# A change to a kernel

A Trainium2 kernel in raw Bass. Each change is traced through the code before it is run; then its result is given, and at the end why.

## The inputs

From the reference program:

~~~python
D_MODEL = 2048
BATCH = 1
SEQ = 512
DEPTH = 1
CHUNK = 64
Q_BLOCK = 128
SB_HEADS = 8
SB_HEAD_DIM = 128
SB_WIDTH = SB_HEADS * SB_HEAD_DIM
SA_HEADS = 8
SA_HEAD_DIM = 128
SA_WIDTH = SA_HEADS * SA_HEAD_DIM
IDX_HEADS = 16
IDX_DIM = 64
TOPK_MAX = 256
RMS_EPS = 1e-6
IN_WIDTH = 4 * SB_WIDTH + 4 * SA_WIDTH + IDX_HEADS * IDX_DIM + IDX_DIM + IDX_HEADS + 2 * D_MODEL
kernel_name = "hybrid_stickbreak_dsa_gated_block"
_drawn_inputs = setup_inputs
def setup_inputs(seed: int = 0) -> dict:
    key = jax.random.key(seed)
    ks = jax.random.split(key, 7)
    x = jax.random.normal(ks[0], (BATCH, SEQ, D_MODEL), jnp.float32)
    norm_gain = 1.0 + 0.01 * jax.random.normal(ks[1], (DEPTH, D_MODEL), jnp.float32)
    w_in = jax.random.normal(ks[2], (DEPTH, D_MODEL, IN_WIDTH), jnp.float32) * D_MODEL ** -0.5
    w_branch_sb = jax.random.normal(ks[3], (DEPTH, SB_WIDTH, D_MODEL), jnp.float32) * SB_WIDTH ** -0.5
    w_branch_sa = jax.random.normal(ks[4], (DEPTH, SA_WIDTH, D_MODEL), jnp.float32) * SA_WIDTH ** -0.5
    w_out = jax.random.normal(ks[5], (DEPTH, D_MODEL, D_MODEL), jnp.float32) * D_MODEL ** -0.5
    final_norm_gain = 1.0 + 0.01 * jax.random.normal(ks[6], (D_MODEL,), jnp.float32)
    return {"x": x, "norm_gain": norm_gain, "w_in": w_in, "w_branch_sb": w_branch_sb,
            "w_branch_sa": w_branch_sa, "w_out": w_out, "final_norm_gain": final_norm_gain}
def setup_inputs(seed=0):
    import zlib
    import numpy as np
    out = dict(_drawn_inputs(seed))
    spreads = {}
    factors = {'norm_gain': 3.462, 'final_norm_gain': 5.574}
    for name, (base, spread) in spreads.items():
        noise = np.random.default_rng([zlib.crc32(name.encode()), seed]).standard_normal(out[name].shape)
        drawn = base * np.exp(spread * noise) if base else spread * noise
        out[name] = __import__('jax').numpy.asarray(drawn.astype(out[name].dtype))
    for name, factor in factors.items():
        out[name] = (out[name] * factor).astype(out[name].dtype)
    return out
~~~

## The kernel

This version passes the check below. Parts that the changes do not touch are left out, as marked.

~~~python
from contextlib import ExitStack
import concourse.bass as bass
from concourse import mybir
D_MODEL, SEQ = 2048, 512
HEADS, HD = 8, 128
IDX_HEADS, IDX_DIM = 16, 64
TOPK = min(256, SEQ // 4)
EPS = 1e-6
P = 128
QT = SEQ // P
KT = D_MODEL // P
CW = 512
NS = KT // 2
RING = 4
LEAD = 2
BIG = 1e30
HIDDEN, TAKEN = -3.0e38, -3.4e38
COL_SB = 0
COL_QIX = 8 * HEADS * HD
COL_KIX = COL_QIX + IDX_HEADS * IDX_DIM
KW = IDX_DIM + IDX_HEADS
COL_GATE = COL_KIX + KW
C_QIX, C_SB, C_SA, C_GATE, C_BRANCH, C_OUT, C_END = 0, 2, 10, 18, 26, 30, 34
# ... lines 24 to 29 left out
TRI = sum(WK)
SMALL = 1024
def build(nc, x, norm_gain, w_in, w_branch_sb, w_branch_sa, w_out, final_gain, out):
    F, R, I = mybir.dt.float32, mybir.dt.float32r, mybir.dt.int32
    ALU, ACT, AX = mybir.AluOpType, mybir.ActivationFunctionType, mybir.AxisListType
    ds = bass.ds
    place = {}
    def at(name, shape, dt, offset):
        return nc.alloc_sbuf_tensor_at(name, [P] + shape, dt, offset=offset)
    top = [(nc.sbuf_base + 31) // 32 * 32]
    def region(name, size):
        place[name] = top[0]
        top[0] += size
        return place[name]
    TILE = 4 * SEQ
# ... lines 45 to 50 left out
    work = region("work", 11 * TILE + 2 * 4 * TRI)
# ... lines 52 to 56 left out
    u_hi = at("u_hi", [KT, SEQ], R, place["u_hi"])
    u_lo = at("u_lo", [KT, SEQ], R, place["u_lo"])
    hres = at("hres", [QT, D_MODEL], F, place["u_hi"])
    area = at("area", [32, SEQ], F, place["area"])
    area_r = at("area_r", [32, SEQ], R, place["area"])
    xs = at("xs", [QT, D_MODEL], F, place["area"])
    stage = at("stage", [2, 2, CW], F, place["stage"])
    w_hi = at("w_hi", [RING, 2, CW], R, place["w_hi"])
    w_lo = at("w_lo", [RING, 2, CW], R, place["w_lo"])
# ... lines 66 to 70 left out
    w2 = work + 6 * TILE + 8 * TRI
    full = at("full", [2, SEQ], F, w2)
    eb = at("eb", [2, SEQ], F, w2 + 2 * TILE)
    og = at("og", [SEQ], F, w2 + 4 * TILE)
    ixw = at("ixw", [KT, KW], F, work + 6 * TILE)
    ixw_hi = at("ixw_hi", [KT, KW], R, work + 6 * TILE + 4 * KT * KW)
    ixw_lo = at("ixw_lo", [KT, KW], R, work + 6 * TILE + 8 * KT * KW)
# ... lines 78 to 83 stand in the diff
    relu = at("relu", [2, SEQ], F, work + 8 * TILE)
    score = at("score", [2, SEQ], F, work + 10 * TILE)
    dist_i = at("dist_i", [TRI], I, work + 3 * TILE)
    o_first = at("o_first", [4, SEQ], F, w2)
    o_in = at("o_in", [8, SEQ], F, work)
    mix = at("mix", [QT, SEQ], F, work + 8 * TILE)
    mix_sa = at("mix_sa", [SEQ], F, work + 12 * TILE)
# ... lines 91 to 96 left out
    far = at("far", [TRI], F, place["far"])
    ident = at("ident", [P], F, place["const"])
    big_ident = at("big_ident", [P], R, place["const"] + 4 * P)
    neg_tri = at("neg_tri", [P], R, place["const"] + 8 * P)
    neg_one = at("neg_one", [P], R, place["const"] + 12 * P)
    before = at("before", [P], F, place["const"] + 16 * P)
# ... lines 103 to 111 left out
    wix = small("wix", [QT, IDX_HEADS])
    gain = small("gain", [KT])
    top8 = small("top8", [8])
    ss, var, root, rinv, tmp, rstd = [small(n, [QT]) for n in ("ss", "var", "root", "rinv", "tmp", "rstd")]
    nmax, psum_p, pinv = [small(n, [QT]) for n in ("nmax", "psum_p", "pinv")]
    slope = small("slope", [HEADS])
    ssq = small("ssq", [QT, 4])
    early = small("early", [QT])
# ... lines 120 to 151 stand in the diff
    z_done, e_step, e_ready, sp_step, sp_ready = sem("z_done"), sem("e_step"), sem("e_ready"), sem("sp_step"), sem("sp_ready")
    sp_hi, sp_lo, c_done = sem("sp_hi"), sem("sp_lo"), sem("c_done")
    w_full, w_low, av_done = sem("w_full"), sem("w_low"), sem("av_done")
    gate_exp, silu_step, o_ready, o_stored = sem("gate_exp"), sem("silu_step"), sem("o_ready"), sem("o_stored")
    lg_ready, max_ready, p_exp, inv_ready, p_ready = sem("lg_ready"), sem("max_ready"), sem("p_exp"), sem("inv_ready"), sem("p_ready")
    pt_done, pt_hi = sem("pt_done"), sem("pt_hi")
    sigmoid_ready = sem("sigmoid_ready")
    o_loaded = [sem(f"o_loaded{i}") for i in range(4)]
    o_first_hi, o_hi, o_lo = sem("o_first_hi"), sem("o_hi"), sem("o_lo")
    branch_sa_done, attn_free, mix_ready, mix_hi, mix_lo = (
        sem("branch_sa_done"), sem("attn_free"), sem("mix_ready"), sem("mix_hi"), sem("mix_lo"))
    res_loaded, fgain_loaded, h_ready, sq_done, y_stored = (
        sem("res_loaded"), sem("fgain_loaded"), sem("h_ready"), sem("sq_done"), sem("y_stored"))
    y_ready = [sem(f"y_ready{i}") for i in range(4)]
    Y_CUTS = (0, 768, 1280, 1536, D_MODEL)
    def y_part(i, part):
        return hg_last[:, i, :] if part == 3 else hres[:, i, Y_CUTS[part]:Y_CUTS[part + 1]]
    early_step, fin_step = sem("early_step"), sem("fin_step")
    hg_ready, last_done = sem("hg_ready"), sem("last_done")
    SCALE = float(HD) ** -0.5
    HALVES = (slice(0, IDX_DIM), slice(IDX_DIM, P))
    def returned(t):
        return o_first[:, t, :] if t < 4 else o_in[:, (t - 4) % 8, :]
    def bank_done(eng, c, e, strips=NS, done=proj_done, m=None):
        if e < 3:
            eng.wait_ge(done, (c if m is None else m) * 3 + (e + 1))
        else:
            eng.wait_ge(strip_used, c * NS + strips)
    SA_LOOPS = ((0, 4), (4, 6), (6, HEADS))
    V_LOOP = 4
    block = nc.Block()
# ... lines 183 to 199 stand in the diff
                               else source(s)[:, :, col:col + CW])
            def rows(w):
# ... lines 202 to 209 stand in the diff
                load_chunk(c, rows(win), c * CW + (COL_GATE - C_GATE * CW))
            with sp.Fori(C_BRANCH, C_OUT) as c:
                load_chunk(c, branch_rows, c * CW - C_BRANCH * CW)
            with sp.Fori(C_OUT, C_END) as c:
                load_chunk(c, rows(wout), c * CW - C_OUT * CW)
            for i in range(QT):
                for part in (0, 1):
                    cols = slice(Y_CUTS[part], Y_CUTS[part + 1])
                    sp.wait_ge(y_ready[part], i + 1)
                    sp.dma_start(out_rows[i][:, cols], hres[:, i, cols]).then_inc(y_stored, 16)
            sp.wait_ge(y_stored, 16 * 4 * QT)
        @block.gpsimd
        def _(pool):
            g = nc.gpsimd
            g.memset(ident[:, :], 0.0).then_inc(consts, 1)
# ... lines 225 to 227 left out
            pool.wait_ge(consts, 4)
            g.affine_select(out=ident[:, :], in_=ident[:, :], compare_op=ALU.not_equal, fill=1.0,
                            base=0, pattern=[[-1, P]], channel_multiplier=1).then_inc(masks, 1)
            g.affine_select(out=before[:, :], in_=before[:, :], compare_op=ALU.is_gt, fill=0.0,
# ... lines 232 to 238 stand in the diff
            pool.wait_ge(consts, 5)
            pool.nop(nofuse=True).then_inc(og_free, 1)
            def store_head(hh):
                pool.wait_ge(o_ready, hh + 1)
# ... lines 243 to 258 left out
            pool.wait_ge(strip_used, NS * C_OUT)
# ... lines 260 to 263 left out
        def _(act):
            A = nc.scalar.activation
            def split_hi(c, s):
                act.wait_ge(strip_loaded[s % 2], c * (16 * NS // 2) + 16 * (s // 2 + 1))
                if not (isinstance(c, int) and NS * c + s < RING):
                    act.wait_ge(strip_used, c * NS + (s - RING + 1))
                A(w_hi[:, s % RING, :, :], stage[:, s % 2, :, :], ACT.Copy).then_inc(strip_hi, 1)
            def chunk(c, steps=()):
                for s in range(NS):
                    split_hi(c, s + LEAD)
                    if s < len(steps) and steps[s]:
                        steps[s]()
            def apart():
                act.nop(nofuse=True)
            def evacuate(c, dst):
                for e in range(4):
                    bank_done(act, c, e)
                    apart()
                    A(dst(e), proj[e][:, :], ACT.Copy).then_inc(proj_free, 1)
            def evacuate_rows(c, dst):
                for i in range(QT):
                    bank_done(act, c, i)
# ... lines 286 to 343 stand in the diff
                        A(area_r[rows_, 16 + 8 * c + 2 * e + par, :], proj[e][rows_, :],
                          ACT.Copy).then_inc(qix_hi_ready, 1)
            def relu_step(qi, s):
                def f():
                    for h in (2 * s, 2 * s + 1):
                        n = IDX_HEADS * (qi - 1) + h
                        act.wait_ge(dots_done, n + 1)
                        if n >= 2:
                            act.wait_ge(relu_used, n - 1)
                        A(relu[:, n % 2, 0:WQ[qi]], attn[h % 4][:, 0:WQ[qi]], ACT.Relu).then_inc(relu_ready, 1)
# ... lines 354 to 366 left out
            def stage_qk(hh, q_slot, k_slot):
                def f():
                    act.wait_ge(strip_used, hh * NS + (NS * C_SA - NS + 3))
                    apart()
                    A(qh[:, :], area[:, ds(q_slot, 1), :], ACT.Copy, scale=SCALE).then_inc(qk_hi, 1)
                    A(kh[:, :], area[:, ds(k_slot, 1), :], ACT.Copy).then_inc(qk_hi, 1)
# ... lines 373 to 433 left out
            def sa_steps(n, slot):
# ... lines 435 to 440 left out
                def turned_high(i):
                    if i == 0:
                        act.wait_ge(pt_done, n * 4 + 4)
                    A(x_hi[:, OK[i]:OK[i] + WK[i]], attn[i][:, 0:WK[i]], ACT.Copy).then_inc(pt_hi, 1)
# ... lines 445 to 464 left out
                def f():
                    for t in ts:
                        if t % 4 == 0:
                            act.wait_ge(o_loaded[t // 4], 16)
                        if t == 4:
                            act.wait_ge(strip_used, NS * C_BRANCH)
                        A(u_hi[:, t, :], returned(t), ACT.Copy).then_inc(o_hi, 1)
                return f
            def sigmoid_steps(c):
                def f(e):
                    def g():
                        t = area[:, 8 * (c - C_BRANCH) + 2 * e:8 * (c - C_BRANCH) + 2 * e + 2, :] \
                            if isinstance(c, int) else area[:, ds(c * 8 + (2 * e - 8 * C_BRANCH), 2), :]
                        A(t, t, ACT.Sigmoid).then_inc(sigmoid_ready, 1)
                    return g
# ... lines 480 to 515 left out
            for i in range(QT):
# ... lines 517 to 524 left out
                for part in (2, 3):
                    cols = slice(Y_CUTS[part], Y_CUTS[part + 1])
# ... lines 527 to 529 left out
        def _(dve):
            V = nc.vector
            def split_lo(c, s):
                dve.wait_ge(strip_hi, c * NS + (s + 1))
                V.tensor_tensor(w_lo[:, s % RING, :, :], stage[:, s % 2, :, :],
                                w_hi[:, s % RING, :, :].bitcast(F), ALU.subtract).then_inc(strip_lo, 1)
            def chunk(c, steps=()):
                for s in range(NS):
                    split_lo(c, s + LEAD)
                    if s < len(steps) and steps[s]:
                        steps[s]()
            def rsqrt(cols, k, first, between=()):
                between = list(between)
                def step(ins):
                    ins.then_inc(norm_step, 1)
                    if between:
                        between.pop(0)()
                v_, r_, t_, y_, s_ = (t[:, cols] for t in (var, root, tmp, rinv, ss))
                step(V.tensor_scalar(v_, s_, 1.0 / D_MODEL, EPS, ALU.mult, ALU.add))
                dve.wait_ge(rooted, k)
                step(V.reciprocal(y_, r_))
                dve.wait_ge(norm_step, first + 2)
                step(V.tensor_tensor(t_, y_, y_, ALU.mult))
                dve.wait_ge(norm_step, first + 3)
                step(V.tensor_tensor(t_, t_, v_, ALU.mult))
                dve.wait_ge(norm_step, first + 4)
                step(V.tensor_scalar(t_, t_, -0.5, 1.5, ALU.mult, ALU.add))
                dve.wait_ge(norm_step, first + 5)
                step(V.tensor_tensor(rstd[:, cols], y_, t_, ALU.mult))
            V.memset(blank[:, :].bitcast(F), 0.0).then_inc(blank_ready, 1)
            for h in range(HEADS):
                V.memset(slope[:, h:h + 1], -(2.0 ** (-8.0 * (h + 1) / HEADS)))
            dve.wait_ge(masks, 3)
# ... lines 563 to 622 stand in the diff
                        h = 16 + 8 * c + 2 * e + par
                        m = V.tensor_tensor(area_r[HALVES[1 - par], h, :], proj[e][rows_, :],
                                            area_r[rows_, h, :].bitcast(F), ALU.subtract)
                    m.then_inc(proj_free, 1)
            def score_step(qi, s):
                w = WQ[qi]
                acc = score[:, qi % 2, 0:w]
                for h in (2 * s, 2 * s + 1):
                    n = IDX_HEADS * (qi - 1) + h
# ... lines 632 to 638 stand in the diff
                        dve.wait_ge(relu_used, n)
                        V.scalar_tensor_tensor(acc, relu[:, n % 2, 0:w], wix[:, qi, h:h + 1], acc,
                                               ALU.mult, ALU.add).then_inc(relu_used, 1)
                if s == NS - 1:
                    dve.wait_ge(relu_used, IDX_HEADS * qi)
# ... lines 644 to 646 left out
            def pick_round(qi, r):
# ... lines 648 to 654 left out
                if r == ROUNDS - 1:
                    dve.wait_ge(pick_step, base + 2)
                    V.tensor_scalar(acc, acc, TAKEN, BIG, ALU.not_equal, ALU.mult).then_inc(pick_step, 1)
                    dve.wait_ge(pick_step, base + 3)
                    t = far[:, OQ[qi]:OQ[qi] + w]
                    V.tensor_tensor(t, t, acc, ALU.add).then_inc(far_ready, 1)
# ... lines 661 to 663 left out
                    def f():
                        if qi >= 2:
                            for r in range(ROUNDS // NS):
                                pick_round(qi - 1, ROUNDS // NS * s + r)
                        if qi < QT:
                            score_step(qi, s)
# ... lines 670 to 674 left out
                def f():
                    dve.wait_ge(qk_hi, hh * 2 + 2)
                    V.scalar_tensor_tensor(ql[:, :], area[:, ds(q_slot, 1), :], SCALE, qh[:, :].bitcast(F),
                                           ALU.mult, ALU.subtract).then_inc(qk_lo, 1)
                    V.tensor_tensor(kl[:, :], area[:, ds(k_slot, 1), :], kh[:, :].bitcast(F),
                                    ALU.subtract).then_inc(qk_lo, 1)
# ... lines 681 to 738 left out
            def sa_steps(n, slot):
# ... lines 740 to 754 left out
                def turned_low(i):
                    dve.wait_ge(pt_hi, n * 4 + i + 1)
                    V.tensor_tensor(x_lo[:, OK[i]:OK[i] + WK[i]], attn[i][:, 0:WK[i]],
                                    x_hi[:, OK[i]:OK[i] + WK[i]].bitcast(F), ALU.subtract).then_inc(w_low, 1)
# ... lines 759 to 782 left out
                def f():
                    for t in ts:
                        dve.wait_ge(o_hi, t - 3)
                        V.tensor_tensor(u_lo[:, t, :], returned(t), u_hi[:, t, :].bitcast(F),
                                        ALU.subtract).then_inc(o_lo, 1)
# ... lines 788 to 794 left out
                def f():
                    for e in range(4):
                        bank_done(dve, c, e, strips=NS // 2)
                        dve.wait_ge(sigmoid_ready, m * 4 + e + 1)
                        V.tensor_tensor(mix[:, e, :], proj[e][:, :], area[:, slot_of(c, e, 0), :],
                                        ALU.mult).then_inc(proj_free, 1)
# ... lines 801 to 831 left out
            def residual(c, tiles=range(QT), done=bank_done):
# ... lines 833 to 838 left out
                for i in tiles:
                    t = hres[:, i, sl]
                    dve.wait_ge(sq_done, m * 4 + i + 1)
                    V.tensor_tensor(t, t, fgain[:, sl], ALU.mult).then_inc(hg_ready, 1)
# ... lines 843 to 851 left out
            for s in range(SHARED, NS):
                t = 2 * (s - SHARED)
                dve.wait_ge(strip_hi, NS * C_LAST + s + 1)
                V.tensor_tensor(last_lo[:, t:t + 2, :], stage[:, s % 2, :, :],
                                last_hi[:, t:t + 2, :].bitcast(F), ALU.subtract).then_inc(strip_lo, 1)
# ... lines 857 to 861 left out
            V.tensor_scalar(early[:, :], ss[:, :], 1.0 / D_MODEL, EPS, ALU.mult, ALU.add).then_inc(early_step, 1)
            for i in range(QT):
                t = hres[:, i, CW * m:D_MODEL]
                dve.wait_ge(last_done, i + 1)
                V.tensor_tensor(t, proj[i][:, :], t, ALU.add).then_inc(h_ready, 1)
                dve.wait_ge(h_ready, 4 * m + i + 1)
                V.tensor_tensor(hg_last[:, i, :], t, fgain[:, CW * m:D_MODEL], ALU.mult).then_inc(hg_ready, 1)
                v_, r_, t_, y_ = (a[:, i:i + 1] for a in (var, root, tmp, rinv))
                dve.wait_ge(early_step, QT + 1)
# ... lines 871 to 877 stand in the diff
                dve.wait_ge(fin_step, 5 * i + 3)
                V.tensor_scalar(t_, t_, -0.5, 1.5, ALU.mult, ALU.add).then_inc(fin_step, 1)
                dve.wait_ge(fin_step, 5 * i + 4)
                V.tensor_tensor(rstd[:, i:i + 1], y_, t_, ALU.mult).then_inc(fin_step, 1)
                dve.wait_ge(fin_step, 5 * i + 5)
                dve.wait_ge(hg_ready, 4 * m + i + 1)
                for part in (0, 1):
                    t = hres[:, i, Y_CUTS[part]:Y_CUTS[part + 1]]
                    V.tensor_scalar(t, t, rstd[:, i:i + 1], None, ALU.mult).then_inc(y_ready[part], 1)
        @block.tensor
        def _(pe):
            def mm3(out_, a_hi, a_lo, b_hi, b_lo, start, stop, free=False):
                nc.tensor.matmul(out_, a_hi, b_hi, start=start, stop=False, skip_group_check=free)
                nc.tensor.matmul(out_, a_hi, b_lo, start=False, stop=False, skip_group_check=free)
                return nc.tensor.matmul(out_, a_lo, b_hi, start=False, stop=stop, skip_group_check=free)
            def strip(c, s, first, last, tokens=None, banks=proj, free_of=None, done=proj_done,
                      ready=None):
                pe.wait_ge(strip_lo, c * NS + (s + 1))
                if ready:
                    ready(2 * s + 1)
                for e in range(4):
                    for j in range(2):
# ... lines 900 to 903 left out
                        cols = slice(P * e, P * e + P)
# ... lines 905 to 916 left out
                m.then_inc(strip_used, 1)
            def chunk(c, steps=(), tokens=None, ready=None):
                def bank_free(e):
                    if tokens == "mixed" and not isinstance(c, int):
                        pe.wait_ge(h_ready, c * 4 + (e - 3 - 4 * C_OUT))
                    elif not (isinstance(c, int) and c == 0):
                        pe.wait_ge(proj_free, c * 4 + (e - 3))
                for s in range(NS):
# ... lines 925 to 942 stand in the diff
                            t == 0, t == KT - 1)
                if ts[-1] == KT - 1:
                    m.then_inc(kw_done, 1)
            def keep_busy(n):
                for _ in range(n):
                    nc.tensor.matmul(proj[3][:, :], blank[:, 0:P], blank[:, :], start=True, stop=True)
            pe.wait_ge(blank_ready, 1)
            keep_busy(4)
# ... lines 951 to 992 stand in the diff
                        q = area_r[:, 16 + h, P * qi:P * qi + P]
                        o_ = attn[h % 4][:, 0:WQ[qi]]
                        nc.tensor.matmul(o_, q, kix_lo[:, 0:WQ[qi]], start=True, stop=False)
                        nc.tensor.matmul(o_, q, kix_hi[:, 0:WQ[qi]], start=False, stop=True).then_inc(dots_done, 1)
                return f
            for c in range(C_SB, C_SB + 4):
# ... lines 999 to 1060 left out
            def branch_chunk(c):
# ... lines 1062 to 1069 left out
                ready = (lambda t: pe.wait_ge(o_lo, t + 1)) if isinstance(c, int) else None
                for s in range(NS):
# ... lines 1072 to 1074 left out
                    else:
                        strip(c, s, s == h, s == NS - 1, banks=attn, free_of=sa_free, done=branch_sa_done,
                              ready=ready)
# ... lines 1078 to 1086 left out
            for i in range(QT):
                for t in range(2 * SHARED, KT):
                    if i == 0 and t % 2 == 0:
                        pe.wait_ge(strip_lo, NS * C_LAST + t // 2 + 1)
                    cols = slice(P * i, P * i + P)
# ... lines 1092 to 1110 left out
~~~

## The check

Each version is built for the chip and then run in the instruction-level simulator with its race detector on. The run must end, and the outputs must be finite and agree with the reference within bounds. A version can fail by a data race, a semaphore race, a deadlock, NaN or inf, wrong values, a read of memory that it has not written, or a refusal by the build. The simulator fills memory that was never written with NaN and refuses most reads of bytes that still belong to an earlier tile. The race detector takes semaphore waits and drains, with what follows from them, as order. Queue order serves between TensorE's matmuls and transposes, except in the row-tile case below; on another engine it does not order a compute instruction's write after an earlier compute instruction's read, whatever the distance. It also counts as data races, when nothing orders them, two engines on one PSUM bank and 32-partition quadrant, reads included; two matmuls from different row tiles of one tiling mode into one bank and quadrant; and two Pool instructions in which different Q7 cores both read or both write the same 16 partitions, the cores being counted from each operand's start partition. A wait on an engine's compute instruction covers its earlier compute instructions. Most reads of SBUF or PSUM bytes last written under another tensor's name are refused, padding included.

## Change 1, to the kernel above

~~~diff
--- before.py
+++ after.py
@@ -78,6 +78,8 @@
     junk = at("junk", [D_MODEL], F, place["u_lo"] + 12 * TILE)
     gain_rows = at("gain_rows", [P], F, place["late"])
     blank = at("blank", [CW], R, place["late"] + 4 * P)
+    rstd_row = at("rstd_row", [SEQ], F, place["late"] + 4 * P + 4 * CW)
+    rstd_cols = at("rstd_cols", [QT, P], F, work + 14 * TILE)
     kix_hi = at("kix_hi", [SEQ], R, work)
     kix_lo = at("kix_lo", [SEQ], R, work + TILE)
     kw_t = at("kw_t", [SEQ], F, work + 2 * TILE)
@@ -120,32 +122,40 @@
     proj = [nc.alloc_psum_tensor(f"proj{i}", [P, CW], F) for i in range(4)]
     attn = [nc.alloc_psum_tensor(f"attn{i}", [P, CW], F) for i in range(4)]
     kw_bank = attn[3]
-    def unit(kp, late):
-        return 2 * kp + late
-    UNITS = KT
-    FIRST_TURNED = {0: 1, 2: 2, 1: 3, 3: 4}
-    UNIT_BANK = [attn[j] for j in (0, 1, 3, 2)] + [attn[(j - 4) % 3] for j in range(4, UNITS)]
-    BEFORE_IT = {4: 0, 5: 1, 6: 3}
+    TURN_BANKS = 3
+    KEYS_FROM = 4
+    def turn_bank(k):
+        return attn[k % TURN_BANKS]
+    def keys_slot(p):
+        return KEYS_FROM + p // 2
+    def raw_u(k):
+        return xs[:, :, P * k:P * k + P]
+    def by_tile(ap):
+        return ap.rearrange("p (i t) -> p i t", i=QT)
     o_dram = nc.dram_tensor("o_scratch", (2 * HEADS, P, SEQ), F, kind="Internal").ap()
     win = w_in[0].rearrange("(t p) e -> p t e", p=P)
     wsb = w_branch_sb[0].rearrange("(t p) e -> p t e", p=P)
     wsa = w_branch_sa[0].rearrange("(t p) e -> p t e", p=P)
     wout = w_out[0].rearrange("(t p) e -> p t e", p=P)
-    x_rows = x[0].rearrange("(i p) d -> i p d", p=P)
+    x_cols = x[0].rearrange("(i p) d -> p i d", p=P)
     out_rows = out[0].rearrange("(i p) d -> i p d", p=P)
     def sem(name):
         return nc.alloc_semaphore(name)
     strip_loaded = [sem("strip_loaded0"), sem("strip_loaded1")]
     strip_hi, strip_lo, strip_used = sem("strip_hi"), sem("strip_lo"), sem("strip_used")
     proj_done, proj_free = sem("proj_done"), sem("proj_free")
-    x_loaded = [sem(f"x_loaded{i}") for i in range(QT)]
+    x_loaded = [sem(f"x_loaded{p}") for p in range(NS)]
     gain_loaded, ixw_loaded, consts, masks = sem("gain_loaded"), sem("ixw_loaded"), sem("consts"), sem("masks")
-    sumsq, norm_step, rooted, xn_ready = sem("sumsq"), sem("norm_step"), sem("rooted"), sem("xn_ready")
+    sumsq, norm_step, rooted = sem("sumsq"), sem("norm_step"), sem("rooted")
+    cols_ready, cols_turned, row_ready = sem("cols_ready"), sem("cols_turned"), sem("row_ready")
+    first_hi, first_lo = sem("first_hi"), sem("first_lo")
+    raw_ready, raw_scaled, un_hi_ready, un_lo_ready = (
+        sem("raw_ready"), sem("raw_scaled"), sem("un_hi_ready"), sem("un_lo_ready"))
     gain_turned, gain_ready, blank_ready = sem("gain_turned"), sem("gain_ready"), sem("blank_ready")
     xt_done, u_hi_ready, u_lo_ready = sem("xt_done"), sem("u_hi_ready"), sem("u_lo_ready")
-    ixw_hi_ready, ixw_lo_ready, kw_done, kw_copied = sem("ixw_hi_ready"), sem("ixw_lo_ready"), sem("kw_done"), sem("kw_copied")
+    ixw_hi_ready, ixw_lo_ready, kw_done, kw_scaled = sem("ixw_hi_ready"), sem("ixw_lo_ready"), sem("kw_done"), sem("kw_scaled")
     kix_hi_ready, kix_lo_ready = sem("kix_hi_ready"), sem("kix_lo_ready")
-    wix_turned, wix_ready, dist_ready, far_ready = sem("wix_turned"), sem("wix_ready"), sem("dist_ready"), sem("far_ready")
+    wix_turned, wix_step, wix_ready, dist_ready, far_ready = sem("wix_turned"), sem("wix_step"), sem("wix_ready"), sem("dist_ready"), sem("far_ready")
     qix_hi_ready = sem("qix_hi_ready")
     dots_done, relu_ready, relu_used, pick_step = sem("dots_done"), sem("relu_ready"), sem("relu_used"), sem("pick_step")
     og_free, qk_hi, qk_lo, v_hi, v_lo = sem("og_free"), sem("qk_hi"), sem("qk_lo"), sem("v_hi"), sem("v_lo")
@@ -183,17 +193,13 @@
     with block:
         @block.sync
         def _(sp):
-            for i in range(QT):
-                sp.dma_start(xs[:, i, :], x_rows[i]).then_inc(x_loaded[i], 16)
-                if i == 0:
-                    sp.dma_start(gain_rows[0:KT, :], norm_gain[0].rearrange("(t p) -> t p", p=P)
-                                 ).then_inc(gain_loaded, 16)
+            def load_x(p):
+                sp.dma_start(xs[:, :, 2 * P * p:2 * P * p + 2 * P], x_cols[:, :, 2 * P * p:2 * P * p + 2 * P]
+                             ).then_inc(x_loaded[p], 16)
             def load_strip(c, s, src):
                 if not (isinstance(c, int) and NS * c + s < 2):
                     sp.wait_ge(strip_lo, c * NS + (s - 1))
                 sp.dma_start(stage[:, s % 2, :, :], src).then_inc(strip_loaded[s % 2], 16)
-                if isinstance(c, int) and NS * c + s == 1:
-                    sp.dma_start(ixw[:, :, :], win[:, :, COL_KIX:COL_KIX + KW]).then_inc(ixw_loaded, 16)
             def load_chunk(c, source, col):
                 for s in range(NS):
                     load_strip(c, s, source(s)[:, :, ds(col, CW)] if not isinstance(col, int)
@@ -202,8 +208,21 @@
                 return lambda s: w[:, 2 * s:2 * s + 2, :]
             def branch_rows(s):
                 return (wsb if s < NS // 2 else wsa)[:, 2 * (s % (NS // 2)):2 * (s % (NS // 2)) + 2, :]
-            for c in range(C_QIX, C_SB):
-                load_chunk(c, rows(win), COL_QIX + CW * c)
+            def first_strip(s):
+                load_strip(C_QIX, s, rows(win)(s)[:, :, COL_QIX:COL_QIX + CW])
+            load_x(0)
+            first_strip(0)
+            load_x(1)
+            first_strip(1)
+            for p in range(2, 5):
+                load_x(p)
+            first_strip(2)
+            for p in range(5, NS):
+                load_x(p)
+            sp.dma_start(ixw[:, :, :], win[:, :, COL_KIX:COL_KIX + KW]).then_inc(ixw_loaded, 16)
+            for s in range(3, NS):
+                first_strip(s)
+            load_chunk(C_QIX + 1, rows(win), COL_QIX + CW)
             with sp.Fori(C_SB, C_GATE) as c:
                 load_chunk(c, rows(win), c * CW + (COL_SB - C_SB * CW))
             with sp.Fori(C_GATE, C_BRANCH) as c:
@@ -232,7 +251,7 @@
                             base=0, pattern=[[1, P]], channel_multiplier=-1).then_inc(masks, 1)
             g.affine_select(out=cst[:, 0, :], in_=cst[:, 0, :], compare_op=ALU.is_gt, fill=-1.0,
                             base=0, pattern=[[1, P]], channel_multiplier=-1).then_inc(masks, 1)
-            pool.wait_ge(xn_ready, 2 * QT)
+            pool.wait_ge(u_lo_ready, KT)
             for i in range(QT):
                 g.iota(dist_i[:, OQ[i]:OQ[i] + WQ[i]], pattern=[[-1, WQ[i]]], base=P * i,
                        channel_multiplier=1).then_inc(dist_ready, 1)
@@ -286,58 +305,80 @@
                     apart()
                     d = dst(slice(P * i, P * i + P))
                     A(d, proj[i][:, :].rearrange("p (h d) -> p h d", h=4), ACT.Copy).then_inc(proj_free, 1)
-            def turned_u_high(n):
-                act.wait_ge(xt_done, FIRST_TURNED[n] if n < 4 else n + 1)
-                tokens = slice(2 * P * (n % 2), 2 * P * (n % 2) + 2 * P)
-                for j in range(2):
-                    k = 2 * (n // 2) + j
-                    A(u_hi[:, k, tokens], UNIT_BANK[n][:, 2 * P * j:2 * P * j + 2 * P], ACT.Copy,
-                      scale=gain[:, k:k + 1]).then_inc(u_hi_ready, 1)
+            def turned_high(k):
+                act.wait_ge(xt_done, k + 1)
+                A(u_hi[:, k, :], turn_bank(k)[:, :], ACT.Copy, scale=gain[:, k:k + 1]).then_inc(u_hi_ready, 1)
+            def turned_raw(k):
+                A(raw_u(k), by_tile(turn_bank(k)[:, :]), ACT.Copy, scale=gain[:, k:k + 1]).then_inc(raw_ready, 1)
+            def turned_pair(p):
+                turned_high(2 * p)
+                turned_high(2 * p + 1)
+                turned_raw(2 * p)
+                turned_raw(2 * p + 1)
+            def normal_high(p):
+                for k in (2 * p, 2 * p + 1):
+                    act.wait_ge(raw_scaled, k + 1)
+                    if k == 2 * p:
+                        act.wait_ge(strip_used, keys_slot(p) + 2)
+                    A(by_tile(u_hi[:, k, :]), raw_u(k), ACT.Copy).then_inc(un_hi_ready, 1)
             def sum_of_squares(i):
-                act.wait_ge(x_loaded[i], 16)
-                if i:
+                if i == 0:
+                    for p in range(NS):
+                        act.wait_ge(x_loaded[p], 16)
+                else:
                     act.wait_ge(sumsq, i)
                 A(junk[:, :], xs[:, i, :], ACT.Square, accum_out=ss[:, i:i + 1]).then_inc(sumsq, 1)
-            def root_of(i):
-                act.wait_ge(norm_step, 6 * i + 1)
-                A(root[:, i:i + 1], var[:, i:i + 1], ACT.Sqrt).then_inc(rooted, 1)
+            act.dma_start(gain_rows[0:KT, :], norm_gain[0].rearrange("(t p) -> t p", p=P)).then_inc(gain_loaded, 16)
             nc.scalar.preload_act_table_set("sqrt_and_others")
-            sum_of_squares(0)
-            root_of(0)
             act.wait_ge(gain_turned, 1)
             A(gain[:, :], kw_bank[:, 0:KT], ACT.Copy).then_inc(gain_ready, 1)
             act.wait_ge(gain_ready, 1)
-            sum_of_squares(1)
-            root_of(1)
-            sum_of_squares(2)
-            root_of(2)
-            turned_u_high(unit(0, 0))
-            sum_of_squares(3)
-            root_of(3)
-            split_hi(0, 0)
-            turned_u_high(unit(0, 1))
+            turned_high(0)
+            act.wait_ge(strip_loaded[0], 16)
+            A(w_hi[:, 0, 0, :], stage[:, 0, 0, :], ACT.Copy).then_inc(first_hi, 1)
+            turned_high(1)
+            A(w_hi[:, 0, 1, :], stage[:, 0, 1, :], ACT.Copy).then_inc(strip_hi, 1)
+            turned_raw(0)
+            turned_raw(1)
+            turned_high(2)
+            turned_high(3)
             split_hi(0, 1)
-            turned_u_high(unit(1, 0))
-            turned_u_high(unit(1, 1))
-            act.wait_ge(ixw_loaded, 16)
-            A(ixw_hi[:, :, :], ixw[:, :, :], ACT.Copy).then_inc(ixw_hi_ready, 1)
-            def next_units_high(kp):
+            turned_raw(2)
+            turned_raw(3)
+            def in_first(s):
                 def f():
-                    turned_u_high(unit(kp, 0))
-                    turned_u_high(unit(kp, 1))
+                    if s + 2 < NS:
+                        turned_pair(s + 2)
+                    if s == 0:
+                        sum_of_squares(0)
+                    elif s == 1:
+                        sum_of_squares(1)
+                        sum_of_squares(2)
+                    elif s == 2:
+                        sum_of_squares(3)
+                        act.wait_ge(norm_step, 1)
+                        A(root[:, :], var[:, :], ACT.Sqrt).then_inc(rooted, 1)
+                        act.wait_ge(ixw_loaded, 16)
+                        A(ixw_hi[:, :, :], ixw[:, :, :], ACT.Copy).then_inc(ixw_hi_ready, 1)
+                    elif s == NS - 1:
+                        normal_high(0)
+                        normal_high(1)
+                return f
+            def in_second(s):
+                def f():
+                    if s < 6:
+                        normal_high(s + 2)
+                    if s == 5:
+                        act.wait_ge(kw_scaled, 1)
+                        for rows_ in HALVES:
+                            A(kix_hi[rows_, :], kw_t[0:IDX_DIM, :], ACT.Copy).then_inc(kix_hi_ready, 1)
+                    if s == 6:
+                        act.wait_ge(dist_ready, QT)
+                        A(far[:, :], dist_i[:, :], ACT.Abs).then_inc(far_ready, 1)
+                        nc.scalar.preload_act_table_set("natural_log_exp_and_others")
                 return f
             for c in range(C_QIX, C_SB):
-                if c == C_QIX:
-                    chunk(c, [next_units_high(kp) for kp in range(2, NS)])
-                else:
-                    act.wait_ge(kw_done, 1)
-                    for rows_ in HALVES:
-                        A(kix_hi[rows_, :], kw_bank[0:IDX_DIM, :], ACT.Copy).then_inc(kix_hi_ready, 1)
-                    A(kw_t[0:KW, :], kw_bank[0:KW, :], ACT.Copy).then_inc(kw_copied, 1)
-                    act.wait_ge(dist_ready, QT)
-                    A(far[:, :], dist_i[:, :], ACT.Abs).then_inc(far_ready, 1)
-                    nc.scalar.preload_act_table_set("natural_log_exp_and_others")
-                    chunk(c)
+                chunk(c, [(in_second if c else in_first)(s) for s in range(NS)])
                 for e in range(4):
                     bank_done(act, c, e)
                     for par, rows_ in enumerate(HALVES):
@@ -563,60 +604,89 @@
             V.tensor_scalar(big_ident[:, :], ident[:, :], BIG, None, ALU.mult)
             V.tensor_copy(neg_tri[:, :], cst[:, 0, :])
             V.tensor_copy(neg_one[:, :], cst[:, 1, :]).then_inc(consts, 1)
-            def turned_u_low(n):
-                dve.wait_ge(u_hi_ready, 2 * n + 2)
-                tokens = slice(2 * P * (n % 2), 2 * P * (n % 2) + 2 * P)
-                for j in range(2):
-                    k = 2 * (n // 2) + j
-                    V.scalar_tensor_tensor(u_lo[:, k, tokens], UNIT_BANK[n][:, 2 * P * j:2 * P * j + 2 * P],
-                                           gain[:, k:k + 1], u_hi[:, k, tokens].bitcast(F),
-                                           ALU.mult, ALU.subtract).then_inc(u_lo_ready, 1)
-            def row_scale(i):
-                dve.wait_ge(sumsq, i + 1)
-                rsqrt(slice(i, i + 1), i + 1, 6 * i)
-                dve.wait_ge(norm_step, 6 * i + 6)
-            def normal(i, cols=slice(0, D_MODEL)):
-                V.tensor_scalar(xs[:, i, cols], xs[:, i, cols], rstd[:, i:i + 1], None,
-                                ALU.mult).then_inc(xn_ready, 1)
-            for i in range(QT - 1):
-                row_scale(i)
-                normal(i, slice(0, CW))
+            def turned_low(k):
+                dve.wait_ge(u_hi_ready, k + 1)
+                V.scalar_tensor_tensor(u_lo[:, k, :], turn_bank(k)[:, :], gain[:, k:k + 1],
+                                       u_hi[:, k, :].bitcast(F), ALU.mult, ALU.subtract).then_inc(u_lo_ready, 1)
+            def scale_raw(p):
+                for k in (2 * p, 2 * p + 1):
+                    dve.wait_ge(raw_ready, k + 1)
+                    V.tensor_tensor(raw_u(k), raw_u(k), by_tile(rstd_row[:, :]), ALU.mult).then_inc(raw_scaled, 1)
+            def normal_low(p):
+                for k in (2 * p, 2 * p + 1):
+                    dve.wait_ge(un_hi_ready, k + 1)
+                    V.tensor_tensor(by_tile(u_lo[:, k, :]), raw_u(k), by_tile(u_hi[:, k, :].bitcast(F)),
+                                    ALU.subtract).then_inc(un_lo_ready, 1)
             dve.wait_ge(gain_ready, 1)
-            turned_u_low(unit(0, 0))
-            row_scale(QT - 1)
-            normal(QT - 1, slice(0, CW))
-            split_lo(0, 0)
-            turned_u_low(unit(0, 1))
+            turned_low(0)
+            dve.wait_ge(first_hi, 1)
+            V.tensor_tensor(w_lo[:, 0, 0, :], stage[:, 0, 0, :], w_hi[:, 0, 0, :].bitcast(F),
+                            ALU.subtract).then_inc(first_lo, 1)
+            turned_low(1)
+            dve.wait_ge(strip_hi, 1)
+            V.tensor_tensor(w_lo[:, 0, 1, :], stage[:, 0, 1, :], w_hi[:, 0, 1, :].bitcast(F),
+                            ALU.subtract).then_inc(strip_lo, 1)
+            turned_low(2)
+            turned_low(3)
             split_lo(0, 1)
-            turned_u_low(unit(1, 0))
-            turned_u_low(unit(1, 1))
-            for i in range(QT):
-                normal(i, slice(CW, D_MODEL))
-            def next_units_low(kp):
+            def in_first(s):
                 def f():
-                    turned_u_low(unit(kp, 0))
-                    turned_u_low(unit(kp, 1))
-                    if kp == 2:
+                    if s + 2 < NS:
+                        turned_low(2 * s + 4)
+                        turned_low(2 * s + 5)
+                    if s == 2:
+                        dve.wait_ge(sumsq, QT)
+                        rsqrt(slice(0, QT), 1, 0)
+                        dve.wait_ge(norm_step, 6)
+                        for i in range(QT):
+                            V.tensor_scalar(rstd_cols[:, i, :], neg_one[:, :].bitcast(F), rstd[:, i:i + 1], -1.0,
+                                            ALU.mult, ALU.mult).then_inc(cols_ready, 1)
                         dve.wait_ge(ixw_hi_ready, 1)
                         V.tensor_tensor(ixw_lo[:, :, :], ixw[:, :, :], ixw_hi[:, :, :].bitcast(F),
                                         ALU.subtract).then_inc(ixw_lo_ready, 1)
+                    elif s == 3:
+                        dve.wait_ge(cols_turned, 1)
+                        V.tensor_copy(rstd_row[:, :], kw_bank[:, :]).then_inc(row_ready, 1)
+                        dve.wait_ge(row_ready, 1)
+                    elif s >= 4:
+                        scale_raw(2 * s - 8)
+                        scale_raw(2 * s - 7)
+                    if s == NS - 1:
+                        normal_low(0)
+                        normal_low(1)
                 return f
+            def index_keys_scaled():
+                dve.wait_ge(kw_done, 1)
+                V.tensor_tensor(kw_t[0:KW, :], kw_bank[0:KW, :], rstd_row[0:KW, :], ALU.mult).then_inc(kw_scaled, 1)
             def index_keys_low():
                 dve.wait_ge(kix_hi_ready, 2)
-                dve.wait_ge(kw_copied, 1)
                 for rows_ in HALVES:
-                    V.tensor_tensor(kix_lo[rows_, :], kw_bank[0:IDX_DIM, :], kix_hi[0:IDX_DIM, :].bitcast(F),
+                    V.tensor_tensor(kix_lo[rows_, :], kw_t[0:IDX_DIM, :], kix_hi[0:IDX_DIM, :].bitcast(F),
                                     ALU.subtract).then_inc(kix_lo_ready, 1)
-                dve.wait_ge(far_ready, 1)
-                V.memset(far[0:P // 2, P // 2:P], BIG)
             def index_weights():
                 dve.wait_ge(wix_turned, 1)
                 V.tensor_scalar(wix[:, :, :],
                                 attn[0][:, 0:QT * KW].rearrange("p (i e) -> p i e", i=QT)[:, :, IDX_DIM:KW],
-                                IDX_HEADS ** -0.5 * IDX_DIM ** -0.5, None, ALU.mult).then_inc(wix_ready, 1)
+                                IDX_HEADS ** -0.5 * IDX_DIM ** -0.5, None, ALU.mult).then_inc(wix_step, 1)
+                dve.wait_ge(wix_step, 1)
+                for i in range(QT):
+                    V.tensor_scalar(wix[:, i, 0:IDX_HEADS // 2], wix[:, i, 0:IDX_HEADS // 2], rstd[:, i:i + 1], None,
+                                    ALU.mult).then_inc(wix_ready, 1)
+            def in_second(s):
+                def f():
+                    if s < 6:
+                        normal_low(s + 2)
+                    if s == 2:
+                        index_keys_scaled()
+                    elif s == 6:
+                        index_keys_low()
+                    elif s == 7:
+                        index_weights()
+                        dve.wait_ge(far_ready, 1)
+                        V.memset(far[0:P // 2, P // 2:P], BIG)
+                return f
             for c in range(C_QIX, C_SB):
-                chunk(c, [next_units_low(kp) for kp in range(2, NS)] if c == C_QIX
-                      else [index_keys_low, index_weights])
+                chunk(c, [(in_second if c else in_first)(s) for s in range(NS)])
                 for e in range(4):
                     dve.wait_ge(qix_hi_ready, 8 * c + 2 * e + 2)
                     for par, rows_ in enumerate(HALVES):
@@ -632,7 +702,7 @@
                     dve.wait_ge(relu_ready, n + 1)
                     if h == 0:
                         if n == 0:
-                            dve.wait_ge(wix_ready, 1)
+                            dve.wait_ge(wix_ready, QT)
                         V.tensor_scalar(acc, relu[:, n % 2, 0:w], wix[:, qi, h:h + 1], None,
                                         ALU.mult).then_inc(relu_used, 1)
                     else:
@@ -871,7 +941,7 @@
                 dve.wait_ge(sq_done, 4 * m + i + 1)
                 V.scalar_tensor_tensor(v_, ssq[:, i, m:m + 1], 1.0 / D_MODEL, early[:, i:i + 1],
                                        ALU.mult, ALU.add).then_inc(fin_step, 1)
-                dve.wait_ge(rooted, QT + i + 1)
+                dve.wait_ge(rooted, i + 2)
                 V.reciprocal(y_, r_).then_inc(fin_step, 1)
                 dve.wait_ge(fin_step, 5 * i + 2)
                 V.tensor_scalar(t_, v_, y_, y_, ALU.mult, ALU.mult).then_inc(fin_step, 1)
@@ -925,18 +995,15 @@
                     strip(c, s, s == 0, s == NS - 1, tokens, free_of=bank_free, ready=ready)
                     if s < len(steps) and steps[s]:
                         steps[s]()
-            def turn_x(i, kp, last=None):
-                n = unit(kp, i // 2)
-                for j in range(2):
-                    k = 2 * kp + j
-                    m = nc.tensor.transpose(UNIT_BANK[n][:, P * (2 * j + i % 2):P * (2 * j + i % 2) + P],
-                                            xs[:, i, P * k:P * k + P], ident[:, :])
-                if i % 2:
-                    m.then_inc(xt_done, 1)
-            def turn_unit(n):
-                pe.wait_ge(u_lo_ready, 2 * BEFORE_IT.get(n, n - 3) + 2)
-                for i in (2 * (n % 2), 2 * (n % 2) + 1):
-                    turn_x(i, n // 2)
+            def turn_x(k):
+                if k % 2 == 0:
+                    pe.wait_ge(x_loaded[k // 2], 16)
+                if k >= TURN_BANKS:
+                    pe.wait_ge(u_lo_ready, k - TURN_BANKS + 1)
+                    pe.wait_ge(raw_ready, k - TURN_BANKS + 1)
+                for i in range(QT):
+                    m = nc.tensor.transpose(turn_bank(k)[:, P * i:P * i + P], xs[:, i, P * k:P * k + P], ident[:, :])
+                m.then_inc(xt_done, 1)
             def index_keys(ts):
                 for t in ts:
                     m = mm3(kw_bank[0:KW, :], ixw_hi[:, t, :], ixw_lo[:, t, :], u_hi[:, t, :], u_lo[:, t, :],
@@ -951,42 +1018,59 @@
             pe.wait_ge(masks, 1)
             pe.wait_ge(gain_loaded, 16)
             nc.tensor.transpose(kw_bank[:, 0:KT], gain_rows[0:KT, :], ident[0:KT, 0:KT]).then_inc(gain_turned, 1)
-            keep_busy(14)
-            for i in range(QT):
-                pe.wait_ge(xn_ready, i + 1)
-                if i == 0:
-                    pe.wait_ge(gain_ready, 1)
-                for kp in range(2):
-                    turn_x(i, kp)
-                keep_busy((9, 11, 8, 7)[i])
+            keep_busy(4)
+            turn_x(0)
+            turn_x(1)
+            keep_busy(6)
+            def first_strip():
+                for j in range(2):
+                    pe.wait_ge(u_lo_ready, j + 1)
+                    if j == 0:
+                        pe.wait_ge(first_lo, 1)
+                    else:
+                        pe.wait_ge(strip_lo, 1)
+                    for e in range(4):
+                        cols = slice(P * e, P * e + P)
+                        m = mm3(proj[e][:, :], w_hi[:, 0, j, cols], w_lo[:, 0, j, cols],
+                                u_hi[:, j, :], u_lo[:, j, :], j == 0, False)
+                m.then_inc(strip_used, 1)
             def between_strips(s):
-                def f():
-                    if s == 0:
-                        pe.wait_ge(xn_ready, 2 * QT)
-                    for n in (unit(s + 2, 0), unit(s + 2, 1)) if s + 2 < NS else ():
-                        turn_unit(n)
-                    if s == 1:
+                if s + 2 < NS:
+                    turn_x(2 * s + 4)
+                    turn_x(2 * s + 5)
+                if s == KEYS_FROM - 1:
+                    pe.wait_ge(cols_ready, QT)
+                    for i in range(QT):
+                        m = nc.tensor.transpose(kw_bank[:, P * i:P * i + P], rstd_cols[:, i, :], ident[:, :])
+                    m.then_inc(cols_turned, 1)
+                elif s >= KEYS_FROM:
+                    if s == KEYS_FROM:
                         pe.wait_ge(ixw_lo_ready, 1)
-                        index_keys((0, 1, 2, 3))
-                    elif s > 1:
-                        index_keys((2 * s, 2 * s + 1))
-                return f
+                        pe.wait_ge(row_ready, 1)
+                    index_keys(range(4 * (s - KEYS_FROM), 4 * (s - KEYS_FROM) + 4))
+            first_strip()
+            turn_x(2)
+            turn_x(3)
+            between_strips(0)
+            for s in range(1, NS):
+                strip(C_QIX, s, False, s == NS - 1, ready=lambda t: pe.wait_ge(u_lo_ready, t + 1))
+                between_strips(s)
             def turn_wix():
-                pe.wait_ge(kw_copied, 1)
+                pe.wait_ge(kw_scaled, 1)
+                pe.wait_ge(u_lo_ready, KT)
+                pe.wait_ge(raw_ready, KT)
                 for i in range(QT):
                     m = nc.tensor.transpose(attn[0][:, KW * i:KW * i + KW], kw_t[0:KW, P * i:P * i + P],
                                             ident[0:KW, 0:KW])
                 m.then_inc(wix_turned, 1)
-            chunk(C_QIX, [between_strips(s) for s in range(NS)],
-                  ready=lambda t: pe.wait_ge(u_lo_ready, 2 * (t + 1)))
-            chunk(C_QIX + 1, [turn_wix])
+            chunk(C_QIX + 1, [None] * 6 + [turn_wix], ready=lambda t: pe.wait_ge(un_lo_ready, t + 1))
             def dots(qi, s):
                 def f():
                     for h in (2 * s, 2 * s + 1):
                         n = IDX_HEADS * (qi - 1) + h
                         if n == 0:
                             pe.wait_ge(kix_lo_ready, 2)
-                            pe.wait_ge(wix_ready, 1)
+                            pe.wait_ge(wix_ready, QT)
                             pe.wait_ge(proj_free, 4 * C_SB)
                         if n >= 4:
                             pe.wait_ge(relu_ready, n - 3)
~~~

### Trace

1. Hunks in order.
- Names: adds `rstd_row` (place "late") and `rstd_cols` (work + 14 TILE).
- Setup: replaces the unit tables with `turn_bank(k)` = `attn[k % 3]`, `keys_slot`, `raw_u(k)` (a view of `xs`), `by_tile` and `x_cols`, and renames or adds semaphores (`raw_ready`, `raw_scaled`, `un_hi_ready`, `un_lo_ready`, `cols_*`, `row_ready`, `first_*`, `kw_scaled`, `wix_step`).
- sync: x arrives in eight column pairs, interleaved with weight strips; the `ixw` load moves later.
- Pool: the iota now waits on `u_lo_ready` 16.
- ScalarE: new `turned_high`, `turned_raw`, `normal_high`, one `Sqrt`, and scaled keys.
- VectorE: new `turned_low`, `scale_raw`, `normal_low`, `rstd_cols`, `rstd_row`, key scaling, and a second scaling of half of `wix`.
- Late constants: `wix_ready` becomes QT; `rooted` becomes i + 2.
- TensorE: `turn_x` per k, `first_strip`, `between_strips`, and `turn_wix` at step 6.

2. Sync and strips. The loads `load_x(0)`, strip 0, `load_x(1)`, strip 1 need no wait. Strip 2 waits for `strip_lo` 1, then x pairs 5 to 7 follow. VectorE reaches the first `strip_lo` after `turned_low(0)`, `first_hi`, `turned_low(1)` and `strip_hi` 1; these need only x pair 0, the gain and strip 0. No cycle stands here.

3. Half of `wix` is scaled by `rstd`. Is that a missing half? Chunk 0 gives index heads 0 to 7 from the unnormalised u, while chunk 1 waits on `un_lo_ready` and gives heads 8 to 15 from normalised u. `kw_t[0:KW]` already carries `rstd_row` for all the weights. Heads 0 to 7 need one more positive factor per query, which `wix[:, i, 0:IDX_HEADS // 2]` supplies. The slice is right.

4. Overwriting `u_hi` while raw readers remain. `normal_high(0)` waits for `strip_used` 4 + 2 = 6. Keys 0 to 3 are issued in `between_strips(4)`, before strip 5, and TensorE completes matmuls in order, so the sixth increment covers them. For p = 2 the wait is 7, after keys 4 to 7. For p = 7 it is 7 + 2 = 9, the first strip of chunk 1, issued after keys 12 to 15. Of `un_lo_ready` that strip needs only 2, supplied by the end of chunk 0, so this does not keep the wait from being met. `normal_low` follows through `un_hi_ready`.

5. The turned banks on ScalarE and VectorE. The first trip on ScalarE is `turned_high(0)`, which reads `attn[0]` and raises `u_hi_ready` to 1. It then runs `act.wait_ge(strip_loaded[0], 16)`, half of `w_hi`, `turned_high(1)` (waits for `xt_done` 2), the other half, and `turned_raw(0)`. The body of `turned_raw` is one activation reading `turn_bank(k)[:, :]`, with no wait inside.

6. VectorE meanwhile runs `turned_low(0)`: `dve.wait_ge(u_hi_ready, 1)`, then a read of all of `attn[0]`, raising `u_lo_ready` to 1. Does anything order this read against the `turned_raw(0)` read? ScalarE would have to wait on `u_lo_ready`, `first_lo`, `strip_lo`, or something derived from them. Its waits up to `turned_raw(0)` are `gain_turned`, `gain_ready`, `xt_done` 1 and 2 and `strip_loaded[0]` 16. `turn_x(0)` and `turn_x(1)` wait only for `x_loaded[0]`, since `k >= TURN_BANKS` is false for them; strip 0's DMA has no wait. In the other direction, VectorE's wait on `u_hi_ready` 1 covers `turned_high(0)` only.

7. Both are reads of the same 2 KiB bank over all four quadrants. The Trainium skill's page on PSUM, the Partial Sum Buffer, says that two different engines on one bank and quadrant collide, reads against reads included, and the check counts this as a race. The pair `turned_raw(0)` and `turned_low(0)` is unordered. It would usually be apart in time, but no semaphore says so.

8. A middle trip: `turned_pair(2)` issues `turned_high(4)`, `turned_high(5)`, `turned_raw(4)`, `turned_raw(5)`. VectorE starts `turned_low(5)` on `attn[2]` at `u_hi_ready` 6 while ScalarE proceeds to the raw copies. With k = 5, nothing ScalarE waits on follows from `u_lo_ready` 6 before `turned_raw(5)`. The last pair, k = 14 and 15, has the same form. `turn_x(k)` does wait on both `u_lo_ready` and `raw_ready`, which protects refilling the bank but not the two readers from each other.

9. `sum_of_squares` reads `xs[:, i, :]`. Is that still x? `raw_u(k)` is `xs[:, :, P * k:P * k + P]`, and `turned_raw(0)` to `turned_raw(5)` precede `sum_of_squares(0)` in `in_first(0)`. Those six blocks then hold transposed features times a gain near 3.46, not the token's own row. The sum would be about (6 × 12 + 10) / 16 ≈ 5 times too large, and later tiles worse. `rstd` comes out wrong, so values would differ beyond bounds.

10. The same place lacks an order too. `turned_raw(5)` writes `xs` and the next ScalarE instruction, the Square, reads it. Between them stand only `x_loaded` waits, not `raw_ready` 6. The Trainium skill's VectorE: DVE Perf Modes page reports that a ScalarE accumulator output used as the next operation's `scale` operand without a semaphore was read stale. It is a second unordered pair.

11. Remaining places. `rstd_cols` is `neg_one` × rstd × -1, which is rstd if `neg_one` holds -1 (its source fill is in left-out lines). The transposes into `attn[3]` wait for `cols_ready` 4; the copy to `rstd_row` precedes the key matmuls through `row_ready`. `wix_ready` reaches 4 as awaited. `rooted` totals 1 before the final phase, matching i + 2. `kw_t` is written by VectorE before ScalarE reads it through `kw_scaled`.

12. Ranking. The earliest fault is the unordered pair of readers on `attn[0]`, with the same form repeated for later k; next comes the unordered write and read of `xs`. The wrong sum of squares would give finite wrong values, but the race detector meets the bank conflict first. The forecast is a data race.

Verdict before the run: it fails with a data race (chance of passing: 3 in 100).

### Result

The version failed with a data race.

~~~text
PsumBankConflict: PSUM bank conflict (core 0): Activation READ(attn0) and the earlier DVE READ(attn0) both use PSUM bank 4, partitions 0-31, and nothing orders them: the earlier instruction is DVE instruction #13 and engine Activation is only synchronized with DVE instructions through #1.
Prior Instruction I-2428 : DVE TensorScalarPtr wait:S[u_hi_ready]>=1 out=[dt.float32r@u_lo_50_set:[[8192, 128], [1, 512]]] in=[dt.float32@attn0_set:[[512, 128], [1, 512]], dt.float32@gain_101_set:[[16, 128], [1, 1]], dt.float32@u_hi_49_set:[[8192, 128], [1, 512]]] op0=AluOpType.mult reverse0=False op1=AluOpType.subtract reverse1=False apply_transpose=False is_tensor_scalar_addr=False is_scalar_tensor_tensor=True is_tensor_tensor_scan=False negate_second_output=False  update:S[u_lo_ready]++1
Current Instruction I-536 : ACT Activation out=[dt.float32@xs_54_set:[[8192, 128], [2048, 4], [1, 128]]] in=[dt.float32@attn0_set:[[512, 128], [1, 512]], 0, dt.float32@gain_101_set:[[16, 128], [1, 1]], 0] func=ActivationFunctionType.Copy  update:S[raw_ready]++1
~~~

## Trying a fix

Steps 5 to 8 found this: Activation I-536 is `turned_raw(0)`, and DVE I-2428, instruction #13, is `turned_low(0)`; Activation is synchronized with DVE only through #1. Every k needs the missing wait. Steps 9 and 10 name the overwritten `xs`, also mended, using `area` slots 16 to 31.

~~~diff
--- before.py
+++ after.py
@@ -310,5 +310,6 @@
                 A(u_hi[:, k, :], turn_bank(k)[:, :], ACT.Copy, scale=gain[:, k:k + 1]).then_inc(u_hi_ready, 1)
             def turned_raw(k):
-                A(raw_u(k), by_tile(turn_bank(k)[:, :]), ACT.Copy, scale=gain[:, k:k + 1]).then_inc(raw_ready, 1)
+                act.wait_ge(u_lo_ready, k + 1)
+                A(area[:, KT + k, :], turn_bank(k)[:, :], ACT.Copy, scale=gain[:, k:k + 1]).then_inc(raw_ready, 1)
             def turned_pair(p):
                 turned_high(2 * p)
@@ -364,4 +365,5 @@
                         normal_high(0)
                         normal_high(1)
+                        act.wait_ge(raw_scaled, KT)
                 return f
             def in_second(s):
@@ -612,5 +614,6 @@
                 for k in (2 * p, 2 * p + 1):
                     dve.wait_ge(raw_ready, k + 1)
-                    V.tensor_tensor(raw_u(k), raw_u(k), by_tile(rstd_row[:, :]), ALU.mult).then_inc(raw_scaled, 1)
+                    V.tensor_tensor(raw_u(k), by_tile(area[:, KT + k, :]), by_tile(rstd_row[:, :]),
+                                    ALU.mult).then_inc(raw_scaled, 1)
             def normal_low(p):
                 for k in (2 * p, 2 * p + 1):
~~~

`u_lo_ready` k + 1 orders both readers of every bank, and VectorE reaches each `turned_low` without needing that raw copy. `xs` now stays intact until `sumsq` 4. ScalarE awaits `raw_scaled` 16 before `area_r` reuses slots 16 to 31; VectorE reaches it before needing anything later from ScalarE. The risks are an unseen tensor in those slots, the size of "late", and another fault hidden so far, so a pass is likely but not certain. Chance of passing: 77 in 100.

The patched version passed the check.

The run confirms that the patched version passes the check; it was not run on a chip. The patch cures the printed fault. The separate reads of a bank give up any overlap, `turned_raw` is no longer scratch in place but fills `area` slots 16 to 31, and ScalarE waits for `raw_scaled` at `KT`. No run tested the move out of `xs` or that wait alone.

## Why change 1 failed

The deciding rule, from the message and the PSUM page, is that reads by two engines of one bank and quadrant must be ordered. Before the change ScalarE read each unit's bank only in the two activations of `turned_u_high`; VectorE followed both through `u_hi_ready`, and reuse waited on `u_lo_ready`. The PSUM page reports that such overlapping reads raise an error and mostly return wrong data, so a chip is exposed; whether this pair overlaps was not run.

The trace in hindsight. Steps 5 to 7 decided it, and the run bears them out: the same bank, the same two reads and the missing order. Recounted: `attn[5 % 3]` is `attn[2]`; the waits 6, 7 and 9 in step 4 hold; six raw blocks precede `sum_of_squares(0)`, and (6 × 12 + 10) / 16 is about 5. "It would usually be apart in time" in step 7 is a guess, and step 11 leaves the `neg_one` fill to unprinted lines. The first result settles only the bank conflict. The wrong sums of step 9 and the unordered pair of step 10 were never shown by a run of their own; the patched version has neither, since the raw copies no longer go to `xs`, and `scale_raw` first writes `xs` after VectorE has waited for `sumsq` at `QT`.

To carry over. When a change adds an access to a PSUM bank, check that it is ordered against every access by another engine to the same bank and 32-partition quadrant, reads against reads included, not only that the bank's refill waits for both. When it also reuses an input buffer as scratch, check the input's later readers.
